# A change to a kernel

A Trainium2 kernel in raw Bass. Each change is traced through the code before it is run; then its result is given, and at the end why.

## The inputs

From the reference program:

~~~python
D_MODEL = 1024
BATCH = 1
SEQ = 1024
DEPTH = 1
D_MIX = D_MODEL
LRU_WIDTH = D_MIX // 2
LRU_BLOCKS = 8
LRU_BLOCK = LRU_WIDTH // LRU_BLOCKS
CONV_WIDTH = 4
LRU_C = 8.0
ATT_HEAD_DIM = 64
ATT_WIDTH = D_MIX - LRU_WIDTH
ATT_HEADS = ATT_WIDTH // (2 * ATT_HEAD_DIM)
ATT_V_DIM = 2 * ATT_HEAD_DIM
Q_BLOCK = 128
ROPE_THETA = 10000.0
D_FF = 4 * D_MODEL
NORM_EPS = 1e-6
IN_COLS = 2 * LRU_WIDTH + 3 * ATT_WIDTH
kernel_name = "hymba_style_rglru_diffattn_layer"
_drawn_inputs = setup_inputs
def setup_inputs(seed: int = 0) -> dict:
    key = jax.random.key(seed)
    ks = jax.random.split(key, 24)
    f32 = jnp.float32
    L = DEPTH
    def nrm(k, shape, scale):
        return jax.random.normal(k, shape, f32) * scale
    def gain(k, n):
        return 1.0 + 0.02 * jax.random.normal(k, (L, n), f32)
    u = jax.random.uniform(ks[10], (L, LRU_WIDTH), f32, 0.9, 0.999)
    a0 = u ** (1.0 / LRU_C)
    lru_lambda = jnp.log(a0) - jnp.log1p(-a0)
    return {
        "x": jax.random.normal(ks[0], (BATCH, SEQ, D_MODEL), f32),
        "norm_mix_pre": gain(ks[1], D_MODEL),
        "w_in": nrm(ks[2], (L, D_MODEL, IN_COLS), D_MODEL ** -0.5),
        "conv_w": nrm(ks[3], (L, CONV_WIDTH, LRU_WIDTH), CONV_WIDTH ** -0.5),
        "conv_b": nrm(ks[4], (L, LRU_WIDTH), 0.01),
        "w_gate_a": nrm(ks[5], (L, LRU_BLOCKS, LRU_BLOCK, LRU_BLOCK), LRU_BLOCK ** -0.5),
        "b_gate_a": nrm(ks[6], (L, LRU_WIDTH), 0.01),
        "w_gate_x": nrm(ks[7], (L, LRU_BLOCKS, LRU_BLOCK, LRU_BLOCK), LRU_BLOCK ** -0.5),
        "b_gate_x": nrm(ks[8], (L, LRU_WIDTH), 0.01),
        "lru_lambda": lru_lambda,
        "lambda_q1": nrm(ks[11], (L, ATT_HEAD_DIM), 0.1),
        "lambda_k1": nrm(ks[12], (L, ATT_HEAD_DIM), 0.1),
        "lambda_q2": nrm(ks[13], (L, ATT_HEAD_DIM), 0.1),
        "lambda_k2": nrm(ks[14], (L, ATT_HEAD_DIM), 0.1),
        "att_head_norm": gain(ks[15], ATT_V_DIM),
        "w_out": nrm(ks[16], (L, D_MIX, D_MODEL), D_MIX ** -0.5),
        "norm_mix_post": gain(ks[17], D_MODEL),
        "norm_mlp_pre": gain(ks[18], D_MODEL),
        "w_up": nrm(ks[19], (L, D_MODEL, D_FF), D_MODEL ** -0.5),
        "w_down": nrm(ks[20], (L, D_FF, D_MODEL), D_FF ** -0.5),
        "norm_mlp_post": gain(ks[21], D_MODEL),
    }
def setup_inputs(seed=0):
    import zlib
    import numpy as np
    out = dict(_drawn_inputs(seed))
    spreads = {}
    factors = {'b_gate_a': 64.0,
     'b_gate_x': 64.0,
     'att_head_norm': 4.179,
     'norm_mix_post': 10.267,
     'norm_mlp_pre': 40.568,
     'norm_mlp_post': 54.55,
     'conv_b': 5.164}
    for name, (base, spread) in spreads.items():
        noise = np.random.default_rng([zlib.crc32(name.encode()), seed]).standard_normal(out[name].shape)
        drawn = base * np.exp(spread * noise) if base else spread * noise
        out[name] = __import__('jax').numpy.asarray(drawn.astype(out[name].dtype))
    for name, factor in factors.items():
        out[name] = (out[name] * factor).astype(out[name].dtype)
    return out
~~~

## The kernel

This version passes the check below. Parts that the changes do not touch are left out, as marked.

~~~python
import math
from contextlib import ExitStack
import numpy as np
import concourse.bass as bass
from concourse import mybir
F32 = mybir.dt.float32
F32R = mybir.dt.float32r
ACT = mybir.ActivationFunctionType
ALU = mybir.AluOpType
AX = mybir.AxisListType
P = 128
D = 1024
T = 1024
KC = D // P
TT = T // P
HALF = 512
# ... lines 17 to 31 left out
N_OUT = 16
P_VA = N_LRU
P_VB = P_VA + N_V
P_QK = P_VB + N_V
P_OUT = P_QK + N_QK
# ... lines 37 to 43 stand in the diff
A11, S2, S1, S3, A12, S4, A22 = range(7)
C_GPRE, C_GMLP = 0, KC
C_CONVW = 2 * KC
C_CONVB = C_CONVW + TAPS * LC
C_BA = C_CONVB + LC
# ... lines 49 to 52 left out
def build(nc, x, weights, gate_weights, columns, lam_rows, post_gains, rope, constants, out):
    with ExitStack() as ctx:
        ctx.enter_context(nc.allow_non_contiguous_dma(reason="small parameters"))
        base = (nc.sbuf_base + 63) // 64 * 64
        KB = 1024
        at_x = base
        at_y = at_x + 64 * KB
        at_v = at_y + 64 * KB
        at_w = at_v + 32 * KB
        at_s = at_w + 24 * KB
        at_c = at_s + 20 * KB
        def sb(name, shape, dt, offset):
            return nc.alloc_sbuf_tensor_at(name, shape, dt, offset=offset)
        xh = sb("xh", [P, KC, T], F32R, at_x)
        xl = sb("xl", [P, KC, T], F32R, at_x + 32 * KB)
        yacc = [sb("yacc0", [P, 4, D], F32, at_x + 16 * KB), sb("yacc1", [P, 4, D], F32, at_x + 48 * KB)]
        x_b = sb("x_b", [P, KC, T], F32, at_x)
        yh = sb("yh", [P, KC, T], F32R, at_y)
# ... lines 71 to 82 left out
        raw = [sb(f"raw{s}", [P, D], F32, at_w + 4 * s * KB) for s in range(2)]
        wh = [sb(f"wh{s}", [P, D], F32R, at_w + (8 + 4 * s) * KB) for s in range(2)]
        wl = [sb(f"wl{s}", [P, D], F32R, at_w + (16 + 4 * s) * KB) for s in range(2)]
# ... lines 86 to 92 left out
        gwl = sb("gwl", [P, 2, P], F32R, at_s + 17 * KB)
        cos_t = sb("cos_t", [P, 2, T], F32, at_s)
        q_sb = sb("q_sb", [P, 2, T], F32, at_s + 8 * KB)
        q_rot = sb("q_rot", [P, T], F32, at_s + 16 * KB)
        wt = [sb("wt0", [P, TT - 2, 2 * P], F32, at_v + 16 * KB), sb("wt1", [P, TT, 2 * P], F32, at_v + 22 * KB)]
        o_sq = sb("o_sq", [P, 2, 2 * P], F32, at_v + 30 * KB)
        diag = [sb("diag01", [P, 2, T], F32, at_x + 40 * KB), sb("diag23", [P, 2, T], F32, at_s)]
        g_post = sb("g_post", [P, D], F32, at_s)
        junk = sb("junk", [P, 2, D], F32, at_s + 8 * KB)
# ... lines 102 to 120 stand in the diff
        end_l = sb("end_l", [P, 2, T], F32R, at_y + 40 * KB)
        g_out = sb("g_out", [P, D], F32, at_y + 48 * KB)
        out_junk = sb("out_junk", [P, D], F32, at_y + 52 * KB)
        small_at = [at_c]
        def small(name, shape, dt=F32):
# ... lines 126 to 140 left out
        mean_sq = small("mean_sq", [P, 5, TT])
        var = small("var", [P, TT])
        root = small("root", [P, TT])
# ... lines 144 to 161 left out
        def bank(b):
            return pair[b // 2][:, HALF * (b % 2):HALF * (b % 2) + HALF]
# ... lines 164 to 170 left out
        def sem(name):
            return ctx.enter_context(nc.semaphore(name))
# ... lines 173 to 177 left out
        raw_loaded = [sem(f"raw_loaded{s}") for s in range(2)]
        w_hi = sem("w_hi")
        w_lo = sem("w_lo")
# ... lines 181 to 265 left out
        t_hi = sem("t_hi")
        t_lo = sem("t_lo")
        s_made = sem("s_made")
        block_hi = sem("block_hi")
# ... lines 270 to 275 stand in the diff
        relu_done = sem("relu_done")
        act_hi = sem("act_hi")
        relu_sq = sem("relu_sq")
        act_lo = sem("act_lo")
        down_done = sem("down_done")
        y_added = sem("y_added")
        fin_sq = sem("fin_sq")
        fin_var = sem("fin_var")
        fin_root = sem("fin_root")
        g_out_loaded = sem("g_out_loaded")
        fin_gained = sem("fin_gained")
        fin_done = sem("fin_done")
        fin_half = sem("fin_half")
        half_done = sem("half_done")
        half_added = sem("half_added")
        stored = sem("stored")
        block = ctx.enter_context(nc.Block())
        def mm3(pe, o, a_hi, a_lo, b_hi, b_lo, first, last):
            pe.matmul(o, a_hi, b_hi, start=first, stop=False)
            pe.matmul(o, a_hi, b_lo, start=False, stop=False)
# ... lines 296 to 301 stand in the diff
        head_sums = bank(6)[:, 2 * P:2 * P + TT * HEADS]
        lru_mix = [22, 24, 26, 28]
        head_mix = [29, 31]
        EARLY_NORM = 2 * TT
# ... lines 306 to 313 left out
        MERGED = GROUPS - 2
# ... lines 315 to 331 left out
        def late_out(j):
            if j < 2:
                return xl[:, 4 * j:4 * j + 2, 0:HALF], xl[:, 4 * j + 2:4 * j + 4, 0:HALF]
            return yh[:, 4 * j - 8:4 * j - 6, HALF:T], yh[:, 4 * j - 6:4 * j - 4, HALF:T]
        late = [(0, 1), (2,), (3,)]
# ... lines 337 to 347 stand in the diff
        def _(sp):
            for t in range(TT):
                if t == TT // 2 - 1:
# ... lines 351 to 360 stand in the diff
            t = TT - 1
            sp.wait_ge(fin_done, TT)
            sp.dma_start(out[0, P * t:P * t + P, 0:HALF], h_sb[:, t, 0:HALF]).then_inc(stored, 16)
            sp.wait_ge(fin_half, 1)
            sp.dma_start(out[0, P * t:P * t + P, HALF:D], h_sb[:, t, HALF:D]).then_inc(stored, 16)
            sp.wait_ge(stored, 16 * (TT + 1))
        @block.gpsimd
        def _(pool):
# ... lines 369 to 420 left out
        def _(pe):
# ... lines 422 to 425 left out
            def feature_bank(slot, o, rh, rl, hf, split_from=None):
                tok = slice(HALF * hf, HALF * hf + HALF)
# ... lines 428 to 436 left out
            def token_piece(slot, j, tiles, bank0, bank_read=None, chunk=lambda k: k, parts=range(2)):
                for kk in parts:
                    k = 2 * j + kk
                    w_cols = slice(HALF * kk, HALF * kk + HALF)
                    for n, t in enumerate(tiles):
                        tok = slice(P * t, P * t + P)
# ... lines 443 to 457 left out
            def gate_products(c):
                pe.wait_ge(xc_lo, c + 1)
                for g in range(2):
                    for hf in range(2):
                        tok = slice(HALF * hf, HALF * hf + HALF)
# ... lines 463 to 513 left out
            def project(n):
                for c in range(chunks_done[0], chunks_done[0] + n):
# ... lines 516 to 526 left out
                    tok = slice(HALF * hf, HALF * hf + HALF)
# ... lines 528 to 604 left out
            def out_part(j, tiles):
                pe.wait_ge(w_lo, P_OUT + j + 1)
                pe.wait_ge(lru_mixed, LC)
                for kk in range(2):
                    k = 2 * j + kk
                    w_cols = slice(HALF * kk, HALF * kk + HALF)
                    for t in tiles:
                        if k == 0:
                            pe.wait_ge(exped, 2 * (steps - 1) + t // 2 + 1)
                        tok = slice(P * t, P * t + P)
# ... lines 615 to 676 left out
            def late_tiles(tiles, order):
                for j in order:
                    w_h, w_l = late_out(j)
                    pe.wait_ge(w_lo, P_UP - 4 + j + 1)
                    for n in tiles:
                        tok = slice(P * (4 + n), P * (4 + n) + P)
# ... lines 683 to 690 left out
            for j in range(2, 4):
                pe.wait_ge(w_lo, P_OUT + j + 1)
# ... lines 693 to 698 left out
            for quarter in range(1, 3):
                for j in range(4):
                    pe.wait_ge(w_lo, P_OUT + 4 * quarter + j + 1)
# ... lines 702 to 707 left out
            first_half_transposes(range(4, KC))
            def up(g2):
                for cc in range(2):
                    pe.wait_ge(w_lo, 2 * g2 + (P_UP - 2) + cc + 1)
# ... lines 712 to 734 stand in the diff
                    pe.wait_ge(bank_taken, taken(i))
                product_part(bank(0), A11, yh[:, k1, b1], yl[:, k1, b1], i, True, True).then_inc(product, 1)
                product_part(bank(3), S2, t_h[1], t_l[1], i, True, True).then_inc(product, 1)
                product_part(bank(1), S1, t_h[0], t_l[0], i, True, True).then_inc(product, 1)
# ... lines 739 to 758 stand in the diff
                    if t >= 2 or not (isinstance(g, int) and g == 0):
                        pe.wait_ge(y_added, 8 * g + t - 1)
                    tok = slice(P * t, P * t + P)
                    for hf in range(2):
                        o = pair[2 + t % 2][:, HALF * hf:HALF * hf + HALF]
                        d = slice(HALF * hf, HALF * hf + HALF)
                        for cc in range(2):
                            mm = mm3(pe, o, xh[:, cc, tok], xl[:, cc, tok], wdh[:, cc, d], wdl[:, cc, d], cc == 0,
                                     cc == 1)
                    mm.then_inc(down_done, 1)
            def last_part(t, hf, n):
                tok = slice(P * t, P * t + P)
                d = slice(HALF * hf, HALF * hf + HALF)
                for cc in range(2):
                    w_hi_part, w_lo_part = (wh[cc], wl[cc]) if n else (wdh[:, cc, :], wdl[:, cc, :])
                    a_hi, a_lo = (end_h, end_l) if n else (xh, xl)
                    mm = mm3(pe, pair[last_pair(t)][:, d], a_hi[:, cc, tok], a_lo[:, cc, tok], w_hi_part[:, d],
                             w_lo_part[:, d], n == 0 and cc == 0, n == 1 and cc == 1)
# ... lines 777 to 783 stand in the diff
                    else:
                        pe.wait_ge(bank_taken, taken(GROUPS - FIRST_W))
# ... lines 786 to 792 stand in the diff
                    mm.then_inc(down_done, 1)
                for t in range(4, TT):
                    pe.wait_ge(y_added, 8 * MERGED + t - 3)
                    for hf in range(2):
# ... lines 797 to 800 left out
                    mm.then_inc(down_done, 1)
            for cc in range(2):
                pe.wait_ge(w_lo, P_UP + cc + 1)
                feature_bank(cc, bank(2 * cc), yh, yl, 0, 16).then_inc(up_done, 1)
                late_transposes(2 * cc)
            for cc in range(2):
                feature_bank(cc, bank(2 * cc + 1), yh, yl, 1, 32).then_inc(up_done, 1)
# ... lines 808 to 821 stand in the diff
        def _(act):
            def hi(p, dst, slot_wait=None):
                s = slot_wait[2]
                act.wait_ge(raw_loaded[s], slot_wait[3])
                if slot_wait[0] is not None:
                    act.wait_ge(slot_wait[0], slot_wait[1])
                act.activation(dst, raw[s][:, :], ACT.Copy).then_inc(w_hi, 1)
# ... lines 829 to 838 left out
            def x_square(t):
# ... lines 840 to 842 left out
                act.activation(u_t[:, t % 2, :], x_sb[:, t, :], ACT.Square,
                               accum_out=mean_sq[:, 0, t:t + 1]).then_inc(squares, 1)
# ... lines 845 to 859 left out
            act.activation(root[:, :], var[:, :], ACT.Sqrt).then_inc(root_ready, 1)
# ... lines 861 to 951 left out
            def exp_step(s):
                i = s % TT
                for m in range(2):
# ... lines 955 to 957 left out
                    act.activation(probs[:, s % 2, m, 0:P * (i + 1)], score_bank(s, m)[:, 0:P * (i + 1)], ACT.Exp,
                                   bias=negmax[:, s % 2, m:m + 1],
                                   accum_out=sum1[:, s % 2:s % 2 + 1] if m else sum0[:, s:s + 1]
# ... lines 961 to 1018 left out
            def y_squares(quarter, tiles=range(4)):
                for n in tiles:
# ... lines 1021 to 1026 left out
                    act.activation(relu[:, done % 2, :], o, ACT.Square,
                                   accum_out=mean_sq[:, 4 if quarter % 2 else 1, t:t + 1]).then_inc(y_squared, 1)
            def h_square(n):
# ... lines 1030 to 1032 left out
                act.activation(junk[:, n % 2, :], h_sb[:, n, :], ACT.Square,
                               accum_out=mean_sq[:, 2, n:n + 1]).then_inc(h_squared, 1)
# ... lines 1035 to 1094 left out
            def act_unit(g, par, cc, hf):
                first = isinstance(g, int) and g == 0
                n, slot = (2 * hf + cc, cc) if first else (4 * g + 2 * cc + hf, hf)
                act.wait_ge(up_done, n + 1)
                if not (first and hf == 0):
                    act.wait_ge(act_lo, n - 1)
                act.activation(relu[:, slot, :], bank(2 * cc + hf), ACT.Relu).then_inc(relu_done, 1)
                act.wait_ge(relu_done, n + 1)
                act.activation(xh[:, 2 * par + cc, HALF * hf:HALF * hf + HALF], relu[:, slot, :],
                               ACT.Square).then_inc(act_hi, 1)
            def t_highs(first, last):
                for n in range(first, last):
# ... lines 1107 to 1126 stand in the diff
            def act_high(dst, hf):
                for cc in range(2):
                    act.activation(dst[:, cc, HALF * hf:HALF * hf + HALF], quad[2 * cc + hf][:, :],
                                   ACT.Copy).then_inc(act_hi, 1)
            def act_highs(g, copies=False):
                for hf in range(2):
                    if copies:
                        first_sums(4 * hf)
# ... lines 1135 to 1142 stand in the diff
                    act.activation(yacc[t // 4][:, t % 4, :], pair[2 + t % 2][:, :], ACT.Copy).then_inc(y_added, 1)
            def relus(g):
                for n in range(4):
                    act.wait_ge(up_done, 4 * g + n + 1)
                    if g > 1:
# ... lines 1148 to 1153 left out
            for cc in range(2):
                act_unit(0, 0, cc, 1)
                hi(None, wh[cc][:, :], (up_done, 3 + cc, cc, 16 * (P_UP // 2 + 2)))
            act.wait_ge(h_squared, TT)
            for cc in range(2):
                hi(None, wdh[:, cc, :], (None, None, cc, 16 * (P_UP // 2 + 3)))
            t_highs(0, 3)
            relus(1)
# ... lines 1162 to 1199 stand in the diff
            def link(ins):
                chain[0] += 1
                ins.then_inc(dve_chain, 1)
                dve.wait_ge(dve_chain, chain[0])
            def lo(dst, src_hi, s, n):
                dve.wait_ge(w_hi, n)
                dve.tensor_tensor(dst, raw[s][:, :], src_hi.bitcast(F32), ALU.subtract).then_inc(w_lo, 1)
            def lo_early(p):
                lo(wl[p % 2][:, :], wh[p % 2][:, :], p % 2, p + 1)
            def rsqrt_pre(sums, v, n, signal):
                dve.tensor_scalar(v, sums, 1.0 / n, EPS, ALU.mult, ALU.add).then_inc(signal, 1)
# ... lines 1211 to 1217 left out
            def split_lo(n, dst_h, dst_l, gain0, b):
# ... lines 1219 to 1221 left out
                dve.scalar_tensor_tensor(dst_l[:, k, cols_], bank(b), cols[:, gain0 + k:gain0 + k + 1],
                                         dst_h[:, k, cols_].bitcast(F32), ALU.mult,
                                         ALU.subtract).then_inc(tr_lo, 1)
# ... lines 1225 to 1236 left out
            for n, t in enumerate((6, 7)):
                dve.wait_ge(x_loaded[t], 16)
                dve.tensor_tensor_reduce(out=u_t[:, 2 + n, :], in0=x_sb[:, t, :], in1=x_sb[:, t, :], scale=1.0,
                                         scalar=0.0, op0=ALU.mult, op1=ALU.add,
                                         accum_out=mean_sq[:, 0, t:t + 1]).then_inc(squares_v, 1)
# ... lines 1242 to 1466 left out
            def late_lo(j):
                p = P_UP - 4 + j
                w_h, w_l = late_out(j)
# ... lines 1470 to 1484 left out
            first = slice(0, 4)
# ... lines 1486 to 1529 left out
            def act_unit(g, par, cc, hf):
                first = isinstance(g, int) and g == 0
# ... lines 1532 to 1536 left out
                tok = slice(HALF * hf, HALF * hf + HALF)
                dve.tensor_tensor(xl[:, 2 * par + cc, tok], relu[:, slot, :], xh[:, 2 * par + cc, tok].bitcast(F32),
                                  ALU.subtract).then_inc(act_lo, 1)
            def sum_step(g, t):
                dve.wait_ge(down_done, 8 * g + t + 1)
                if isinstance(g, int) and g == 1 and t == 0:
                    dve.wait_ge(y_added, TT)
                y = yacc[t // 4][:, t % 4, :]
                dve.tensor_tensor(y, y, pair[2 + t % 2][:, :], ALU.add).then_inc(y_added, 1)
# ... lines 1546 to 1576 stand in the diff
                dve.wait_ge(product, 8 * i + 3)
                dve.wait_ge(bank_taken, taken(i) + 1)
                dve.tensor_tensor(u5[:, :], u2[:, :], bank(1), ALU.add).then_inc(bank_taken, 1)
                dve.wait_ge(product, 8 * i + 4)
# ... lines 1581 to 1588 stand in the diff
                dve.wait_ge(product, 8 * i + 6)
                dve.tensor_tensor(quad[1][:, :], u5[:, :], bank(1), ALU.add).then_inc(bank_taken, 1)
                square(1, i)
                dve.wait_ge(product, 8 * i + 7)
                dve.tensor_tensor(quad[2][:, :], quad[2][:, :], bank(2), ALU.add).then_inc(bank_taken, 1)
                square(2, i)
                dve.wait_ge(product, 8 * i + 8)
                dve.tensor_tensor(quad[3][:, :], quad[3][:, :], bank(3), ALU.add).then_inc(bank_taken, 1)
                square(3, i)
            def act_lows(dst_h, dst_l, g, hf):
                for cc in range(2):
                    tok = slice(HALF * hf, HALF * hf + HALF)
                    dve.wait_ge(act_hi, 4 * g + 2 * hf + cc + 1)
                    dve.tensor_tensor(dst_l[:, cc, tok], quad[2 * cc + hf][:, :], dst_h[:, cc, tok].bitcast(F32),
                                      ALU.subtract).then_inc(act_lo, 1)
            def down_window(i):
# ... lines 1605 to 1628 stand in the diff
            def input_blocks():
                f = (yh, yl)
                b1, b2, k1, k2 = slice(0, HALF), slice(HALF, T), slice(0, J), slice(J, 2 * J)
                def y(n, k, b):
# ... lines 1633 to 1635 left out
                link(dve.tensor_tensor(t_f[0], y(0, k1, b2), y(1, k1, b2), ALU.add))
                link(dve.tensor_tensor(t_f[0], t_f[0], y(0, k1, b1), ALU.subtract))
                dve.tensor_tensor(t_f[0], t_f[0], y(1, k1, b1), ALU.subtract).then_inc(t_raw, 1)
                link(dve.tensor_tensor(t_f[2], y(0, k2, b2), y(1, k2, b2), ALU.add))
                dve.wait_ge(t_raw, 1)
                dve.tensor_tensor(t_f[1], t_f[2], t_f[0], ALU.subtract).then_inc(t_raw, 1)
                link(dve.tensor_tensor(t_f[2], t_f[2], y(0, k1, b2), ALU.subtract))
                dve.tensor_tensor(t_f[2], t_f[2], y(1, k1, b2), ALU.subtract).then_inc(t_raw, 1)
                t_split(0, 1)
                t_split(2, 3)
            def last_input_block():
                k2, b1 = slice(J, 2 * J), slice(0, HALF)
                dve.wait_ge(up_done, 4 * FIRST_W)
                link(dve.tensor_tensor(t_f[3], yh[:, k2, b1].bitcast(F32), yl[:, k2, b1].bitcast(F32), ALU.add))
                dve.wait_ge(t_raw, 2)
                dve.tensor_tensor(t_f[3], t_f[3], t_f[1], ALU.subtract).then_inc(t_raw, 1)
# ... lines 1652 to 1659 left out
            for cc in range(2):
                act_unit(0, 0, cc, 1)
                lo(wl[cc][:, :], wh[cc][:, :], cc, P_UP + 2 + cc + 1)
            down_lo(0, True)
            input_blocks()
            squares_of(1)
            for cc in range(2):
                lo(wl[cc][:, :], wh[cc][:, :], cc, P_UP + 6 + cc + 1)
            for hf in range(2):
# ... lines 1669 to 1685 stand in the diff
                dve.wait_ge(down_done, 8 * MERGED + t + 1)
                dve.tensor_tensor(y, y, pair[last_pair(t)][:, :], ALU.add).then_inc(y_added, 1)
            def last_half_sum(hf):
                t = TT - 1
                y = yacc[t // 4][:, t % 4, HALF * hf:HALF * hf + HALF]
                o = pair[last_pair(t)][:, HALF * hf:HALF * hf + HALF]
                if hf == 0:
                    dve.wait_ge(half_done, 1)
                    dve.tensor_tensor(y, y, o, ALU.add).then_inc(half_added, 1)
                else:
                    dve.wait_ge(down_done, 8 * MERGED + t + 1)
                    dve.tensor_tensor(y, y, o, ALU.add).then_inc(y_added, 1)
# ... lines 1698 to 1728 stand in the diff
    r = D // n_cols
    w = w.reshape(-1, r, P, w.shape[1] // n_cols, n_cols)
    return w.transpose(3, 0, 2, 1, 4).reshape(-1, P, D)
def column_pieces(w):
    return w.reshape(KC, P, -1, P).transpose(2, 1, 0, 3).reshape(-1, P, D)
def lay_out_weights(w_in, w_out, w_up, w_down):
# ... lines 1735 to 1739 left out
    down = w_down.reshape(GROUPS, 2, P, D)
# ... lines 1741 to 1790 left out
~~~

## The check

Each version is built for the chip and then run in the instruction-level simulator with its race detector on. The run must end, and the outputs must be finite and agree with the reference within bounds. A version can fail by a data race, a semaphore race, a deadlock, NaN or inf, wrong values, a read of memory that it has not written, or a refusal by the build. The simulator fills memory that was never written with NaN and refuses most reads of bytes that still belong to an earlier tile. The race detector takes semaphore waits and drains, with what follows from them, as order. Queue order serves between TensorE's matmuls and transposes, except in the row-tile case below; on another engine it does not order a compute instruction's write after an earlier compute instruction's read, whatever the distance. It also counts as data races, when nothing orders them, two engines on one PSUM bank and 32-partition quadrant, reads included; two matmuls from different row tiles of one tiling mode into one bank and quadrant; and two Pool instructions in which different Q7 cores both read or both write the same 16 partitions, the cores being counted from each operand's start partition. A wait on an engine's compute instruction covers its earlier compute instructions. Most reads of SBUF or PSUM bytes last written under another tensor's name are refused, padding included.

## Change 1, to the kernel above

~~~diff
--- before.py
+++ after.py
@@ -37,7 +37,7 @@
 P_UP = P_OUT + N_OUT
 GROUPS = FF // (2 * P)
 PIECES = P_UP + 4 * GROUPS
-J = 2
+J = 3
 JC = J * P
 REST = KC - 2 * J
 FIRST_W = 3
@@ -102,19 +102,23 @@
         wdh = sb("wdh", [P, 2, D], F32R, at_s)
         wdl = sb("wdl", [P, 2, D], F32R, at_s + 8 * KB)
         relu = sb("relu", [P, 2, HALF], F32, at_s + 16 * KB)
-        wbh = sb("wbh", [P, 7, JC], F32R, at_w + 8 * KB)
-        wbl = sb("wbl", [P, 7, JC], F32R, at_w + 15 * KB)
-        woh = sb("woh", [P, 2, REST * P], F32R, at_x + 40 * KB)
-        wol = sb("wol", [P, 2, REST * P], F32R, at_x + 44 * KB)
-        s_raw = sb("s_raw", [P, 4, JC], F32, at_v + 24 * KB)
-        t_h = [sb(f"t{n + 1}h", [P, J, HALF], F32R, at_v + 8 * n * KB)[:, :, :] for n in range(3)]
-        t_l = [sb(f"t{n + 1}l", [P, J, HALF], F32R, at_v + (8 * n + 4) * KB)[:, :, :] for n in range(3)]
-        t_f = [sb(f"t{n + 1}f", [P, J, HALF], F32, at_v + (8 * n + 4) * KB)[:, :, :] for n in range(3)]
+        up_h = sb("up_h", [P, 2, D], F32R, at_w + 8 * KB)
+        up_l = sb("up_l", [P, 2, D], F32R, at_w)
+        s_h = {n: sb(f"s{n}h", [P, JC], F32R, at_w + 16 * KB + 1536 * m) for m, n in enumerate((S1, S2, S4))}
+        s_at = {S1: at_w + 16 * KB + 3 * 1536, S2: at_w + 16 * KB + 4 * 1536, S4: at_v + 30 * KB}
+        s_l = {n: sb(f"s{n}l", [P, JC], F32R, s_at[n]) for n in (S1, S2, S4)}
+        s_f = {n: sb(f"s{n}f", [P, JC], F32, s_at[n]) for n in (S1, S2, S4)}
+        wd_f = sb("wd_f", [P, 2, D], F32, at_s + 8 * KB)
+        wl_f = [sb(f"wl_f{cc}", [P, D], F32, at_w + (16 + 4 * cc) * KB) for cc in range(2)]
+        t_at = [(at_v, at_v + 6 * KB), (at_v + 12 * KB, at_v + 18 * KB), (at_v + 24 * KB, at_x + 40 * KB)]
+        t_h = [sb(f"t{n + 1}h", [P, J, HALF], F32R, a)[:, :, :] for n, (a, _) in enumerate(t_at)]
+        t_l = [sb(f"t{n + 1}l", [P, J, HALF], F32R, b)[:, :, :] for n, (_, b) in enumerate(t_at)]
+        t_f = [sb(f"t{n + 1}f", [P, J, HALF], F32, b)[:, :, :] for n, (_, b) in enumerate(t_at)]
         t_f.append(hm_a[:, 0:J, HALF:T])
         t_h.append(yh[:, 0:J, HALF:T])
         t_l.append(yl[:, 0:J, HALF:T])
         quad = [sb(f"quad{n}", [P, HALF], F32, at_x + (8 + 2 * n) * KB) for n in range(4)]
-        m1 = sb("m1", [P, HALF], F32, at_w + 22 * KB)
+        m1 = sb("m1", [P, HALF], F32, at_x + 46 * KB)
         u2 = sb("u2", [P, HALF], F32, at_s + 16 * KB)
         u5 = sb("u5", [P, HALF], F32, at_s + 18 * KB)
         end_h = sb("end_h", [P, 2, T], F32R, at_y + 32 * KB)
@@ -270,6 +274,10 @@
         block_lo = sem("block_lo")
         product = sem("product")
         m_copied = sem("m_copied")
+        up_loaded = sem("up_loaded")
+        down_loaded = sem("down_loaded")
+        down_hi = sem("down_hi")
+        down_lo_done = sem("down_lo_done")
         bank_taken = sem("bank_taken")
         squared = sem("squared")
         up_done = sem("up_done")
@@ -296,6 +304,7 @@
             return pe.matmul(o, a_lo, b_hi, start=False, stop=last)
         def groups_upto(s):
             return sum(n % TT // 4 + 1 for n in range(s + 1))
+        last_norms = [(0, 1), (2, 3), (4,), (5,), (6,), (7,)]
         def last_pair(t):
             return (2 + t) % 4
         w_banks = (7, 5)
@@ -337,11 +346,19 @@
         hm_banks = (0, 1, 2, 3, 1, 3, 4, 5)
         def pieces_of(t):
             return t[:, :].rearrange("p (k c) -> p k c", c=P)
-        def flat(ap):
-            return ap.rearrange("p a b -> p (a b)")
-        def block_source(n):
-            return {A11: raw[0][:, 0:JC], A12: raw[0][:, JC:2 * JC], A22: raw[1][:, JC:2 * JC], S1: s_raw[:, 0, :],
-                    S2: s_raw[:, 1, :], S3: s_raw[:, 2, :], S4: s_raw[:, 3, :]}[n]
+        piece_blocks = {A11: (0, 0), A12: (0, JC), S3: (1, 0), A22: (1, JC)}
+        def block_of(n, pieces, sums):
+            if n in piece_blocks:
+                cc, c = piece_blocks[n]
+                return pieces[cc][:, c:c + JC]
+            return sums[n][:, :]
+        def rest_of(cc, pieces):
+            return pieces[cc][:, 2 * JC:D]
+        up_hs = [up_h[:, cc, :] for cc in range(2)]
+        up_ls = [up_l[:, cc, :] for cc in range(2)]
+        up_fs = [raw[cc][:, :] for cc in range(2)]
+        N_RAW = P_UP + 4 * FIRST_W - 2
+        LAST_W = GROUPS - FIRST_W - 1
         def taken(i):
             return 8 * i
         @block.sync
@@ -351,10 +368,30 @@
                     sp.dma_start(raw[0][:, :], weights[0]).then_inc(raw_loaded[0], 16)
                 sp.dma_start(x_sb[:, t, :], x[0, P * t:P * t + P, :]).then_inc(x_loaded[t], 16)
             sp.dma_start(raw[1][:, :], weights[1]).then_inc(raw_loaded[1], 16)
-            with sp.Fori(0, PIECES // 2 - 1) as i:
+            with sp.Fori(0, N_RAW // 2 - 1) as i:
                 for s in range(2):
                     sp.wait_ge(w_lo, 2 * i + s + 1)
                     sp.dma_start(raw[s][:, :], weights[2 * i + s + 2]).then_inc(raw_loaded[s], 16)
+            sp.wait_ge(w_lo, N_RAW)
+            def load_up(i):
+                if isinstance(i, int) and i == 0:
+                    sp.wait_ge(up_done, 4 * FIRST_W)
+                else:
+                    sp.wait_ge(product, 8 * i)
+                for cc in range(2):
+                    sp.dma_start(raw[cc][:, :], weights[4 * i + (P_UP + 4 * FIRST_W - 2) + cc]).then_inc(up_loaded, 16)
+            def load_down(i):
+                sp.wait_ge(down_done, 8 * i + 8 * (FIRST_W - 1))
+                for cc in range(2):
+                    sp.dma_start(wd_f[:, cc, :], weights[4 * i + P_UP + 4 * FIRST_W + cc]).then_inc(down_loaded, 16)
+            load_up(0)
+            load_down(0)
+            with sp.Fori(1, LAST_W + 1) as i:
+                load_up(i)
+                load_down(i)
+            sp.wait_ge(product, 8 * LAST_W + 8)
+            for cc in range(2):
+                sp.dma_start(wl_f[cc][:, :], weights[PIECES - 2 + cc]).then_inc(down_loaded, 16)
             for t in range(TT - 1):
                 sp.wait_ge(fin_done, t + 1)
                 sp.dma_start(out[0, P * t:P * t + P, :], h_sb[:, t, :]).then_inc(stored, 16)
@@ -712,23 +749,24 @@
                     for mm in feature_piece(cc, pair[cc], yh, yl):
                         mm.then_inc(up_done, 1)
             def product_part(o, n, b_h, b_l, i, first, last):
-                pe.wait_ge(block_lo, 7 * i + n + 1)
+                pe.wait_ge(block_lo, 9 * i + n + 1)
+                w_h, w_l = block_of(n, up_hs, s_h), block_of(n, up_ls, s_l)
                 for k in range(J):
                     w = slice(P * k, P * k + P)
-                    mm = mm3(pe, o, wbh[:, n, w], wbl[:, n, w], b_h[:, k, :], b_l[:, k, :], first and k == 0,
+                    mm = mm3(pe, o, w_h[:, w], w_l[:, w], b_h[:, k, :], b_l[:, k, :], first and k == 0,
                              last and k == J - 1)
                 return mm
-            def rest_part(cc, hf, g, first):
-                pe.wait_ge(w_lo, 4 * g + P_UP - 2 + cc + 1)
+            def rest_part(cc, hf, i, first):
+                pe.wait_ge(block_lo, 9 * i + 8 + cc)
+                w_h, w_l = rest_of(cc, up_hs), rest_of(cc, up_ls)
                 tok = slice(HALF * hf, HALF * hf + HALF)
                 for k in range(REST):
                     w = slice(P * k, P * k + P)
-                    mm = mm3(pe, bank(2 * cc + hf), woh[:, cc, w], wol[:, cc, w], yh[:, 2 * J + k, tok],
+                    mm = mm3(pe, bank(2 * cc + hf), w_h[:, w], w_l[:, w], yh[:, 2 * J + k, tok],
                              yl[:, 2 * J + k, tok], first and k == 0, k == REST - 1)
                 return mm
             def up_winograd(i):
                 k1, k2, b1, b2 = slice(0, J), slice(J, 2 * J), slice(0, HALF), slice(HALF, T)
-                g = i + FIRST_W
                 if isinstance(i, int) and i == 0:
                     pe.wait_ge(relu_done, 4 * FIRST_W)
                 else:
@@ -739,20 +777,23 @@
                 product_part(bank(2), S3, t_h[2], t_l[2], i, True, True).then_inc(product, 1)
                 pe.wait_ge(m_copied, i + 1)
                 product_part(bank(0), A12, yh[:, k2, b1], yl[:, k2, b1], i, True, False)
-                rest_part(0, 0, g, False).then_inc(product, 1)
+                rest_part(0, 0, i, False).then_inc(product, 1)
                 pe.wait_ge(bank_taken, taken(i) + 2)
                 product_part(bank(1), S4, yh[:, k2, b2], yl[:, k2, b2], i, True, False)
-                rest_part(0, 1, g, False).then_inc(product, 1)
+                rest_part(0, 1, i, False).then_inc(product, 1)
                 pe.wait_ge(bank_taken, taken(i) + 4)
                 product_part(bank(2), A22, t_h[3], t_l[3], i, True, False)
-                rest_part(1, 0, g, False).then_inc(product, 1)
+                rest_part(1, 0, i, False).then_inc(product, 1)
                 pe.wait_ge(bank_taken, taken(i) + 1)
-                rest_part(1, 1, g, True).then_inc(product, 1)
+                rest_part(1, 1, i, True).then_inc(product, 1)
             def up_waits(g2):
                 pe.wait_ge(relu_done, 2 * g2)
-            def down(g, wait_piece):
+            def down(g):
                 pe.wait_ge(act_lo, 4 * g + 2)
-                pe.wait_ge(w_lo, wait_piece)
+                if isinstance(g, int) and g < FIRST_W - 1:
+                    pe.wait_ge(w_lo, 4 * g + P_UP + 6)
+                else:
+                    pe.wait_ge(down_lo_done, 2 * g - 2 * (FIRST_W - 2))
                 for t in range(TT):
                     if t == TT // 2:
                         pe.wait_ge(act_lo, 4 * g + 4)
@@ -777,7 +818,7 @@
                 return mm
             def down_last():
                 pe.wait_ge(act_lo, 4 * MERGED + 4)
-                pe.wait_ge(w_lo, PIECES - 2)
+                pe.wait_ge(down_lo_done, 2 * LAST_W + 2)
                 for t in range(4):
                     if t < 2:
                         pe.wait_ge(y_added, 8 * MERGED + t - 1)
@@ -786,7 +827,7 @@
                     for hf in range(2):
                         last_part(t, hf, 0)
                 pe.wait_ge(act_lo, 4 * GROUPS)
-                pe.wait_ge(w_lo, PIECES)
+                pe.wait_ge(down_lo_done, 2 * LAST_W + 4)
                 for t in range(4):
                     for hf in range(2):
                         mm = last_part(t, hf, 1)
@@ -808,14 +849,14 @@
             for g in range(1, FIRST_W):
                 up_waits(2 * g)
                 up(2 * g)
-                down(g - 1, 4 * g + P_UP + 2)
+                down(g - 1)
             pe.wait_ge(t_lo, 4)
             up_winograd(0)
-            down(FIRST_W - 1, 4 * FIRST_W + P_UP + 2)
+            down(FIRST_W - 1)
             with pe.Fori(1, MERGED - FIRST_W + 1) as i:
                 up_winograd(i)
                 g = i + (FIRST_W - 1)
-                down(g, 4 * g + P_UP + 6)
+                down(g)
             up_winograd(MERGED - FIRST_W + 1)
             down_last()
         @block.scalar
@@ -1107,20 +1148,19 @@
                     act.wait_ge(t_raw, n + 1)
                     act.activation(t_h[n], t_f[n], ACT.Copy).then_inc(t_hi, 1)
             def block_his(i):
-                if isinstance(i, int) and i == 0:
-                    act.wait_ge(up_done, 4 * FIRST_W)
-                else:
-                    act.wait_ge(product, 8 * i)
-                for cc in range(2):
-                    act.wait_ge(raw_loaded[cc], 32 * i + 16 * (P_UP // 2 + 2 * FIRST_W))
+                act.wait_ge(up_loaded, 32 * i + 32)
                 for n in range(7):
-                    if n == S2:
+                    if n in (S2, S1, S3):
                         act.wait_ge(s_made, 4 * i + 3)
                     elif n == S4:
                         act.wait_ge(s_made, 4 * i + 4)
-                    act.activation(wbh[:, n, :], block_source(n), ACT.Copy).then_inc(block_hi, 1)
+                    act.activation(block_of(n, up_hs, s_h), block_of(n, up_fs, s_f), ACT.Copy).then_inc(block_hi, 1)
                 for cc in range(2):
-                    act.activation(woh[:, cc, :], raw[cc][:, 2 * JC:D], ACT.Copy).then_inc(w_hi, 1)
+                    act.activation(rest_of(cc, up_hs), rest_of(cc, up_fs), ACT.Copy).then_inc(block_hi, 1)
+            def down_his(i):
+                act.wait_ge(down_loaded, 32 * i + 32)
+                for cc in range(2):
+                    act.activation(wdh[:, cc, :], wd_f[:, cc, :], ACT.Copy).then_inc(down_hi, 1)
             def m1_copy(i):
                 act.wait_ge(product, 8 * i + 1)
                 act.activation(m1[:, :], bank(0), ACT.Copy).then_inc(m_copied, 1)
@@ -1135,8 +1175,6 @@
                     act.wait_ge(squared, 4 * g - 1 + hf)
                     act.wait_ge(down_done, 8 * g - 4 + 4 * hf)
                     act_high(xh, hf)
-                for cc in range(2):
-                    hi(None, wdh[:, cc, :], (None, None, cc, 32 * g + 16 * (P_UP // 2 + 3)))
             def first_sums(first):
                 for t in range(first, first + 4):
                     act.wait_ge(down_done, t + 1)
@@ -1162,38 +1200,43 @@
             for cc in range(2):
                 hi(None, wh[cc][:, :], (None, None, cc, 32 + 16 * (P_UP // 2 + 2)))
             act_highs(1, True)
+            for cc in range(2):
+                hi(None, wdh[:, cc, :], (None, None, cc, 32 + 16 * (P_UP // 2 + 3)))
             relus(2)
             block_his(0)
             t_highs(3, 4)
             act_highs(2)
             with act.Fori(1, GROUPS - FIRST_W) as i:
                 m1_copy(i - 1)
+                down_his(i - 1)
                 block_his(i)
                 act_highs(i + (FIRST_W - 1))
-            i = MERGED - FIRST_W + 1
-            m1_copy(i)
-            act.wait_ge(product, 8 * i + 8)
+            m1_copy(LAST_W)
+            down_his(LAST_W)
+            act.wait_ge(product, 8 * LAST_W + 8)
             act.wait_ge(squared, 4 * (GROUPS - 1))
             for hf in range(2):
                 act_high(end_h, hf)
+            act.wait_ge(down_loaded, 32 * LAST_W + 64)
             for cc in range(2):
-                hi(None, wh[cc][:, :], (None, None, cc, 16 * (PIECES // 2)))
-            act.wait_ge(w_lo, PIECES)
-            for t in range(TT):
-                y = yacc[t // 4][:, t % 4, :]
-                if t >= 1:
-                    act.wait_ge(fin_sq, t)
-                if t == TT - 1:
-                    act.wait_ge(half_added, 1)
-                    act.activation(out_junk[:, 0:HALF], y[:, 0:HALF], ACT.Square, accum_out=mean_sq[:, 4, t:t + 1])
-                    act.wait_ge(y_added, 8 * MERGED + t + 1)
-                    act.activation(out_junk[:, HALF:D], y[:, HALF:D], ACT.Square,
-                                   accum_out=mean_sq[:, 3, t:t + 1]).then_inc(fin_sq, 1)
-                else:
-                    act.wait_ge(y_added, 8 * MERGED + t + 1)
-                    act.activation(out_junk[:, :], y, ACT.Square, accum_out=mean_sq[:, 3, t:t + 1]).then_inc(fin_sq, 1)
-                act.wait_ge(fin_var, t + 1)
-                act.activation(root[:, t:t + 1], var[:, t:t + 1], ACT.Sqrt).then_inc(fin_root, 1)
+                act.activation(wh[cc][:, :], wl_f[cc][:, :], ACT.Copy).then_inc(down_hi, 1)
+            for n, pair_ in enumerate(last_norms):
+                for t in pair_:
+                    y = yacc[t // 4][:, t % 4, :]
+                    if t >= 1:
+                        act.wait_ge(fin_sq, t)
+                    if t == TT - 1:
+                        act.wait_ge(half_added, 1)
+                        act.activation(out_junk[:, 0:HALF], y[:, 0:HALF], ACT.Square, accum_out=mean_sq[:, 4, t:t + 1])
+                        act.wait_ge(y_added, 8 * MERGED + t + 1)
+                        act.activation(out_junk[:, HALF:D], y[:, HALF:D], ACT.Square,
+                                       accum_out=mean_sq[:, 3, t:t + 1]).then_inc(fin_sq, 1)
+                    else:
+                        act.wait_ge(y_added, 8 * MERGED + t + 1)
+                        act.activation(out_junk[:, :], y, ACT.Square, accum_out=mean_sq[:, 3, t:t + 1]).then_inc(fin_sq, 1)
+                ts = slice(pair_[0], pair_[-1] + 1)
+                act.wait_ge(fin_var, n + 1)
+                act.activation(root[:, ts], var[:, ts], ACT.Sqrt).then_inc(fin_root, 1)
         @block.vector
         def _(dve):
             chain = [0]
@@ -1546,31 +1589,36 @@
             def down_lo(g, up_next):
                 for cc in range(2):
                     lo(wdl[:, cc, :], wdh[:, cc, :], cc, 4 * g + P_UP + (4 if up_next else 2) + cc + 1)
-            def s_blocks(i):
-                for cc in range(2):
-                    dve.wait_ge(raw_loaded[cc], 32 * i + 16 * (P_UP // 2 + 2 * FIRST_W))
+            def s_blocks(i, first):
+                dve.wait_ge(up_loaded, 32 * i + 32)
                 a11, a12 = raw[0][:, 0:JC], raw[0][:, JC:2 * JC]
                 a21, a22 = raw[1][:, 0:JC], raw[1][:, JC:2 * JC]
-                dve.tensor_tensor(s_raw[:, 0, :], a21, a22, ALU.add).then_inc(s_made, 1)
-                dve.tensor_tensor(s_raw[:, 2, :], a11, a21, ALU.subtract).then_inc(s_made, 1)
-                dve.wait_ge(s_made, 4 * i + 1)
-                dve.tensor_tensor(s_raw[:, 1, :], s_raw[:, 0, :], a11, ALU.subtract).then_inc(s_made, 1)
-                dve.wait_ge(s_made, 4 * i + 3)
-                dve.tensor_tensor(s_raw[:, 3, :], a12, s_raw[:, 1, :], ALU.subtract).then_inc(s_made, 1)
+                if first:
+                    dve.tensor_tensor(s_f[S1][:, :], a21, a22, ALU.add).then_inc(s_made, 1)
+                    dve.tensor_tensor(a21, a11, a21, ALU.subtract).then_inc(s_made, 1)
+                else:
+                    dve.wait_ge(s_made, 4 * i + 1)
+                    dve.tensor_tensor(s_f[S2][:, :], s_f[S1][:, :], a11, ALU.subtract).then_inc(s_made, 1)
+                    dve.wait_ge(s_made, 4 * i + 3)
+                    dve.tensor_tensor(s_f[S4][:, :], a12, s_f[S2][:, :], ALU.subtract).then_inc(s_made, 1)
             def block_los(i, blocks):
                 for n in blocks:
-                    dve.wait_ge(block_hi, 7 * i + n + 1)
-                    dve.tensor_tensor(wbl[:, n, :], block_source(n), wbh[:, n, :].bitcast(F32),
-                                      ALU.subtract).then_inc(block_lo, 1)
+                    dve.wait_ge(block_hi, 9 * i + n + 1)
+                    dve.tensor_tensor(block_of(n, up_ls, s_l), block_of(n, up_fs, s_f),
+                                      block_of(n, up_hs, s_h).bitcast(F32), ALU.subtract).then_inc(block_lo, 1)
             def rest_lo(i, cc):
-                dve.wait_ge(w_hi, 4 * i + 4 * FIRST_W + P_UP - 2 + cc + 1)
-                dve.tensor_tensor(wol[:, cc, :], raw[cc][:, 2 * JC:D], woh[:, cc, :].bitcast(F32),
-                                  ALU.subtract).then_inc(w_lo, 1)
+                dve.wait_ge(block_hi, 9 * i + 8 + cc)
+                dve.tensor_tensor(rest_of(cc, up_ls), rest_of(cc, up_fs), rest_of(cc, up_hs).bitcast(F32),
+                                  ALU.subtract).then_inc(block_lo, 1)
+            def down_los(i, cc):
+                dve.wait_ge(down_hi, 2 * i + cc + 1)
+                dve.tensor_tensor(wdl[:, cc, :], wd_f[:, cc, :], wdh[:, cc, :].bitcast(F32),
+                                  ALU.subtract).then_inc(down_lo_done, 1)
             def square(n, i):
                 dve.wait_ge(bank_taken, taken(i) + 5 + n)
                 dve.scalar_tensor_tensor(quad[n][:, :], quad[n][:, :], 0.0, quad[n][:, :], ALU.max,
                                          ALU.mult).then_inc(squared, 1)
-            def recombine(i, s_next):
+            def recombine(i):
                 dve.wait_ge(product, 8 * i + 2)
                 dve.wait_ge(m_copied, i + 1)
                 dve.tensor_tensor(u2[:, :], m1[:, :], bank(3), ALU.add).then_inc(bank_taken, 1)
@@ -1581,8 +1629,8 @@
                 dve.tensor_tensor(quad[2][:, :], u2[:, :], bank(2), ALU.add).then_inc(bank_taken, 1)
                 dve.wait_ge(bank_taken, taken(i) + 2)
                 dve.tensor_tensor(quad[3][:, :], u5[:, :], bank(2), ALU.add).then_inc(bank_taken, 1)
-                if s_next:
-                    s_blocks(i + 1)
+                for cc in range(2):
+                    down_los(i, cc)
                 dve.wait_ge(product, 8 * i + 5)
                 dve.tensor_tensor(quad[0][:, :], m1[:, :], bank(0), ALU.add).then_inc(bank_taken, 1)
                 square(0, i)
@@ -1605,24 +1653,26 @@
                 g = i + (FIRST_W - 1)
                 for t in range(TT):
                     sum_step(g - 1, t)
-                    if t == 0:
-                        block_los(i, (A11, S2, S1))
-                    elif t == 1:
-                        block_los(i, (S3, A12, S4))
+                    if t == 1:
+                        s_blocks(i, True)
                     elif t == 2:
+                        s_blocks(i, False)
+                    elif t == 3:
+                        block_los(i, (A11, S2))
+                    elif t == 4:
+                        block_los(i, (S1, S3))
+                    elif t == 5:
+                        block_los(i, (A12, S4))
+                    elif t == 6:
                         block_los(i, (A22,))
                         rest_lo(i, 0)
-                    elif t == 3:
+                    elif t == 7:
                         rest_lo(i, 1)
-                    elif t == 4:
-                        act_lows(xh, xl, g, 0)
-                    if isinstance(i, int) and i == 0:
-                        if t == 5:
-                            t_split(1, 2)
-                        elif t == 6:
-                            t_split(3, 4)
-                act_lows(xh, xl, g, 1)
-                down_lo(g, True)
+                if isinstance(i, int) and i == 0:
+                    t_split(1, 2)
+                    t_split(3, 4)
+                for hf in range(2):
+                    act_lows(xh, xl, g, hf)
             def t_split(n, highs):
                 dve.wait_ge(t_hi, highs)
                 dve.tensor_tensor(t_l[n], t_f[n], t_h[n].bitcast(F32), ALU.subtract).then_inc(t_lo, 1)
@@ -1669,17 +1719,18 @@
                 act_lows(xh, xl, 1, hf)
             down_lo(1, True)
             squares_of(2)
-            s_blocks(0)
             last_input_block()
             down_window(0)
-            with dve.Fori(1, GROUPS - FIRST_W) as i:
-                recombine(i - 1, True)
+            with dve.Fori(1, LAST_W + 1) as i:
+                recombine(i - 1)
                 down_window(i)
-            recombine(MERGED - FIRST_W + 1, False)
+            recombine(LAST_W)
             for hf in range(2):
                 act_lows(end_h, end_l, GROUPS - 1, hf)
             for cc in range(2):
-                lo(wl[cc][:, :], wh[cc][:, :], cc, PIECES - 1 + cc)
+                dve.wait_ge(down_hi, 2 * LAST_W + 2 + cc + 1)
+                dve.tensor_tensor(wl[cc][:, :], wl_f[cc][:, :], wh[cc][:, :].bitcast(F32),
+                                  ALU.subtract).then_inc(down_lo_done, 1)
             dve.wait_ge(g_out_loaded, 16)
             def last_sum(t):
                 y = yacc[t // 4][:, t % 4, :]
@@ -1698,31 +1749,33 @@
             def last_gain(t):
                 dve.wait_ge(y_added, 8 * MERGED + t + 1)
                 dve.tensor_tensor(y_gain[:, t, :], yacc[t // 4][:, t % 4, :], g_out[:, :], ALU.mult).then_inc(fin_gained, 1)
-            def last_norm(t):
-                ts = slice(t, t + 1)
-                dve.wait_ge(fin_sq, t + 1)
-                if t == TT - 1:
+            def last_norm(n):
+                ts = slice(last_norms[n][0], last_norms[n][-1] + 1)
+                dve.wait_ge(fin_sq, last_norms[n][-1] + 1)
+                if last_norms[n][-1] == TT - 1:
                     link(dve.tensor_tensor(mean_sq[:, 3, ts], mean_sq[:, 3, ts], mean_sq[:, 4, ts], ALU.add))
                 rsqrt_pre(mean_sq[:, 3, ts], var[:, ts], D, fin_var)
-                dve.wait_ge(fin_root, t + 1)
+                dve.wait_ge(fin_root, n + 1)
                 rsqrt_post(var[:, ts], root[:, ts], t1[:, ts], t2[:, ts], rstd[:, 3, ts])
             def last_residual(t, cols_, signal):
                 dve.wait_ge(fin_gained, t + 1)
                 dve.wait_ge(h_back[t], 16)
                 dve.scalar_tensor_tensor(h_sb[:, t, cols_], y_gain[:, t, cols_], rstd[:, 3, t:t + 1],
                                          h_sb[:, t, cols_], ALU.mult, ALU.add).then_inc(signal, 1)
-            for t in range(TT - 1):
-                last_sum(t)
-                last_gain(t)
-                if t == TT - 2:
-                    last_half_sum(0)
-                last_norm(t)
-                last_residual(t, slice(0, D), fin_done)
+            for n in range(len(last_norms) - 1):
+                for t in last_norms[n]:
+                    last_sum(t)
+                    last_gain(t)
+                    if t == TT - 2:
+                        last_half_sum(0)
+                last_norm(n)
+                for t in last_norms[n]:
+                    last_residual(t, slice(0, D), fin_done)
             t = TT - 1
             last_half_sum(1)
             dve.wait_ge(half_added, 1)
             last_gain(t)
-            last_norm(t)
+            last_norm(len(last_norms) - 1)
             last_residual(t, slice(0, HALF), fin_done)
             last_residual(t, slice(HALF, D), fin_half)
 def row_pieces(w, n_cols):
~~~

### Trace

1. The diff in order, without judgement.
- J goes 2→3: JC=384, REST=2. `wbh/wbl/woh/wol/s_raw` go. `up_h` (at_w+8K), `up_l` (at_w, over raw), `s_h/s_l/s_f`, `wd_f` (over wdl) and `wl_f` (over wl) arrive; t1..t3 and m1 move.
- Semaphores `up_loaded`, `down_loaded`, `down_hi`, `down_lo_done`; `block_hi/block_lo` count 9 per trip.
- SP: the raw loop stops at N_RAW; load_up/load_down follow.
- PE: product_part, rest_part, down and down_last take new operands and waits.
- ACT: block_his, down_his, the last wh copies, paired norms.
- DVE: s_blocks split in two, in-place los, down_los, down_window reordered, paired norms.

2. Layout. A t buffer is 3·512·4 = 6 KiB. t1 takes at_v 0–12K, t2 12–24K, t3h 24–30K, S4 30–31.5K, all inside the 32K region. t3l takes at_x+40–46K and m1 46–48K, between xl chunks 0–1 (32–40K) and yacc1 (48K). s1h, s2h, s4h, s1f, s2f are five of 1536 bytes from at_w+16K, ending at 23.5K of 24K. No two live tensors overlap except the deliberate f/l pairs. Nothing grows past its region.

3. Which pieces are loaded? GROUPS=16, LAST_W=12. The old waits give up g at P_UP+4g−2 and down g at P_UP+4g+4. `load_up(i)` uses P_UP+10+4i, which is up i+3; i=12 gives up 15. `load_down(i)` uses P_UP+12+4i, which is down i+2; i=12 gives down 14 at P_UP+60. The tail takes PIECES−2 and PIECES−1. The raw loop ends at piece P_UP+9 (down 1), whose lo brings w_lo to P_UP+10 = N_RAW, what SP waits for. The counts agree.

4. DMA overwrites. load_up(0) waits w_lo N_RAW and up_done 12; load_up(i) waits product 8i, the last product of up_winograd(i−1), so PE has finished reading up_l, up_h and s_l. load_down(0) waits down_done 16, after down(0) and down(1); load_down(i) waits 8i+16, after down(i+1). The two DMAs of a pair share a semaphore, but waits use full totals (32i+32), and the next pair's issue lies behind products or downs that depend on this one. Closed.

5. In-place order on DVE, trip i. S1 := a21+a22; a21 := a11−a21; wait s_made 4i+1; S2 := S1−a11; wait s_made 4i+3; S4 := a12−S2. The A11 lo overwrites a11, read by S2: the wait at 4i+3 covers S2. The S1 lo overwrites S1, also read by S2: same wait. The A12 lo at t=5 overwrites a12, read by S4. sum_step 5 waits down t=5, before which PE waited `y_added` 8g+4, the sum at t=3, issued after S4. Closed through PE.

6. Is the S2 lo (t=3) ordered after S4's read of s_f[S2]? It waits block_hi 9i+2, and ACT's S2 hi waits only s_made 4i+3; sum_step 3 reaches back only to the sum of t=1. No wait covers S4. Likewise `tensor_tensor(a21, a11, a21, ...)` follows S1's read of a21 with no wait. Both writers also read the same bytes they write, element for element. The passing kernel holds this exact shape: `t_f[1], t_f[2], t_f[0]` reads t_f[2], and the next instruction writes `t_f[2], t_f[2], ...` with no wait between. As that version passes the detector, an in-place update of this exact shape, after a queue-earlier read on the same engine, is evidently not reported. On the engine, the Trainium skill's VectorE page says the queue is strict FIFO and describes the missing order as stale reads after a write, not this direction. A residual risk remains.

7. ACT against DVE. S3's hi reads raw[1][0:384] after s_made 4i+3, past the a21 rewrite. S1 and S2 his wait 4i+3, S4 waits 4i+4. Each lo waits its own hi (block_hi 9i+n+1; rest at 9i+8+cc), so no lo overwrites what ACT still reads. DVE's lo order A11,S2,S1,S3,A12,S4,A22,rest0,rest1 matches indices 0–8, and PE waits block_lo 9i+n+1 and 9i+8+cc.

8. Names. PE reads s_l, up_l and wl, last written under those names. DVE reads s_f, raw, wd_f and wl_f, written by DVE or DMA under those names before each lo; raw is reloaded before its next read. t_f[3] is hm_a and t_l[3] is yl with 0:3; hm_a's declaration is left out. t_split's pairing in the other entries implies it lies over yl, but its size is unseen.

9. Winograd indices: k1=0:3, k2=3:6, rest chunks 6 and 7; columns 768:1024 of each piece. t_h[3] takes yh 0:3, second half, which no product uses as a plain operand. Each product ends with the same start/stop flags over J steps. Algebra is unchanged, since S3 is still a11−a21, now in raw[1].

10. First trips for deadlock. PE: down(1) → up_winograd(0) → down(2). DVE down_window(0) sums down(1), makes S blocks after up_loaded 32 (SP released by up_done 12), and waits ACT block_his(0), itself waiting up_loaded 32 and the S blocks. t_highs(3,4) has t_raw 4 from last_input_block, so t_split(3,4) and t_lo 4 follow. act_highs(2) waits down_done 12 and 16, met by down(1). up_winograd(0) runs; m1_copy(0), down_his(0), recombine(0) give down_lo_done 2, which down(2) wants: 2·2−2=2. SP load_up(1) waits product 8, load_down(1) waits down_done 24. ACT's block_his(1) follows load_up(1). No cycle.

11. Middle trip i=6: down_los(6) brings down_lo_done to 14; down(8) waits 2·8−2=14. load_down(6) needs down_done 64, after down(7), which precedes up_winograd(6) on PE. wdh is overwritten only after that same wait. wdl is written in place after down_hi.

12. Last trip. down_los(12) gives 26, as down_last waits. SP waits product 104 before filling wl_f over the S tensors; ACT waits down_loaded 32·12+64 = 448 = 14·32. down_hi reaches 28, DVE waits 27 and 28; down_lo_done reaches 28, PE waits 28. wh overwrites up_h after all products.

13. Moved wdh hi for down 1: now after act_highs(1, True), whose first_sums wait all of down(0). raw_loaded value 32+16·(P_UP/2+3) equals the old expression at g=1. act_lows now run after sum 7, which waits all of down(g−1), so xl is free.

14. Norm pairs: six groups; fin_var and fin_root count 1..6 on both sides. DVE waits fin_sq 2,4,5,6,7,8; ACT writes squares in tile order. Tile 6 is group 4, so last_half_sum(0) precedes last_norm(4). Adjacent columns make valid slices. The removed ACT wait on w_lo PIECES is replaced by y_added waits, and out_junk's bytes are free after product 104.

15. Hidden lines: Pool's reloads (h_back, g_out) are left out, so whether one waits on w_lo past N_RAW, or lands over at_v+30K, cannot be read.

16. Weighing: counts, piece numbers and buffer lifetimes close. The riskiest new access is the S2 lo over s_f[S2] after S4's read; the closest support is the passing pair on t_f[2] in input_blocks. A report there would be a data race; otherwise the forecast is a pass.

Verdict before the run: it passes the check (chance of passing: 70 in 100).

### Result

The version failed with a semaphore race.

~~~text
SemaphoreRace: SP (I-247) increments semaphore 216:down_loaded from 416 to 432 and is not ordered after Activation (I-5065)'s wait for it >= 416, which can be met by SP (I-236) (incremented it to 400), SP (I-243) (incremented it to 416) and also by SP (I-243) (incremented it to 416) and this update: on hardware the wait may pass after either.
~~~

## Trying a fix

Activation's wait is the one in `down_his(LAST_W)`: 32·12+32 = 416. SP's I-247 is the first of the two `wl_f` loads, taking `down_loaded` to 432. The change put both loads on that semaphore behind only `sp.wait_ge(product, 8 * LAST_W + 8)`. The last product needs `m_copied` 13 and four `bank_taken` counts of its trip, all signalled before `down_los`; none needs `down_his(12)`. Step 4 wrongly closed this. Earlier pairs hold: `load_down(i)` waits for down(i+1), which needs `down_lo_done` 2i, hence `down_his(i-1)`; `load_up` follows products that need its blocks. While they stay on `down_loaded`, SP must order the tail loads after that wait, or after its counted increments. Waiting for `down_hi` 26, signalled after Activation's wait, supplies this and leaves the counts alone.

~~~diff
--- before.py
+++ after.py
@@ -391,4 +391,5 @@
                 load_down(i)
             sp.wait_ge(product, 8 * LAST_W + 8)
+            sp.wait_ge(down_hi, 2 * LAST_W + 2)
             for cc in range(2):
                 sp.dma_start(wl_f[cc][:, :], weights[PIECES - 2 + cc]).then_inc(down_loaded, 16)
~~~

`down_hi` reaches 26 only after Activation has passed its wait for 416, so both tail increments follow it. `down_his(12)` needs loads already issued, so no cycle arises, and increment 27 needs `down_loaded` 448, after SP's new wait. Counts and memory are unchanged. The remaining risk is a fault later in the tail, in the grouped norms or in left-out Pool waits; the in-place S2 update is a smaller doubt. A pass is likely. Chance of passing: 84 in 100.

The patched version passed the check.

The patched version passed, which confirms the cause; it was not run on a chip. The patch cures the fault: SP now issues the tail loads only after Activation's wait for 416, and on a chip too none can fill that count. It gives up an overlap: the `wl_f` loads also wait for both `wdh` copies, though they touch other bytes. Waiting for `down_hi` 25 would already follow that wait.

## Why change 1 failed

Where a wait counts DMA increments that its engine does not yet know complete, an increment that it does not count is safe only when ordered after the wait or after the increments it counts. The Trainium skill's DMA page gives the hazard: a later DMA's engine completions can fill an earlier one's total, so a chip could copy a partly landed `wd_f`, probably rarely, with `up_winograd(12)` between the issues. Before the change, SP's `w_lo` wait ordered each reload after its slot's use.

The trace in hindsight. Step 4 went wrong: "the next pair's issue lies behind products or downs that depend on this one. Closed." That holds for loop trips and was extended unchecked to the tail. Full-total waits do not help where a later DMA may add to the count before the counted increments have arrived.

Step 12 set the tail beside the totals 26, 448 and 28 and asked whether the counts were reached and the bytes free, not whether the 416 wait had passed before the next increment. Listing what precedes the last product on PE would have shown the gap.

Step 6's in-place shapes, the `a21` rewrite and the S2 lo after S4's read, stand unchanged in the patched version, so the check does not report them; that settles nothing about the chip. Step 6 also credits the strict FIFO queue to the wrong page: the Trainium skill states it on its TensorE and PSUM pages. Step 16 ranked that access above the real one.

To carry over. When a later DMA reuses a load semaphore, as after a loop, check that its increment is ordered after each earlier wait on that semaphore, or after the increments that the wait counts, not merely after the last use of the bytes that it overwrites; otherwise the later DMA can fill the earlier count.
